# A change to a kernel

A Trainium2 kernel in raw Bass. Each change is traced through the code before it is run; then its result is given, and at the end why.

## The inputs

From the reference program:

~~~python
D_MODEL = 1024
BATCH = 1
SEQ = 512
DEPTH = 1
D_MIX = D_MODEL
D_A = D_MIX // 2
D_B = D_MIX - D_A
CHUNK = 128
H_A = 4
HD_A = D_A // H_A
H_B = 4
HD_B = D_B // H_B
CONV_W = 31
D_FF = 4 * D_MODEL
IN_COLS = 2 * D_A + 2 * D_B
EPS = 1e-6
HEAD_DIM = 64
DSA_HEADS = 8
DIFF_HEADS = 4
DIFF_DIM = 64
IDX_HEADS = 8
IDX_DIM = 64
TOPK_MAX = 256
D_FF_2 = 4 * D_MODEL
ROPE_THETA = 10000.0
Q_BLOCK = 128
NEG = -1e30
DSA_W = DSA_HEADS * HEAD_DIM
DIFF_W = DIFF_HEADS * 2 * DIFF_DIM
MIX_W = DSA_W + DIFF_W
IN_SIZES = (DSA_W, DSA_W, DSA_W,
            IDX_HEADS * IDX_DIM, IDX_DIM, IDX_HEADS,
            DIFF_W, DIFF_W, DIFF_W)
IN_COLS_2 = int(sum(IN_SIZES))
SPLIT_POINTS = tuple(int(v) for v in np.cumsum(IN_SIZES)[:-1])
f32 = jnp.float32
_drawn_inputs = setup_inputs
def setup_inputs(seed=0):
    out = dict(first_inputs(seed))
    for name, value in second_inputs(seed + 1).items():
        if name != "x":
            out[name + "_2"] = value
    return out
def setup_inputs(seed=0):
    import zlib
    import numpy as np
    out = dict(_drawn_inputs(seed))
    spreads = {}
    factors = {'sgu_ln_g': 9.54,
     'sgu_ln_b': 23.607,
     'conv_ln_b': 3.391,
     'g_post_mix_2': 3.989,
     'g_pre_mlp_2': 12.617,
     'g_post_mlp_2': 45.136,
     'g_diff_sub_2': 12.129,
     'lambda_q1_2': 43.528,
     'lambda_k1_2': 200.0,
     'lambda_q2_2': 2.781,
     'sgu_b': 3.059}
    for name, (base, spread) in spreads.items():
        noise = np.random.default_rng([zlib.crc32(name.encode()), seed]).standard_normal(out[name].shape)
        drawn = base * np.exp(spread * noise) if base else spread * noise
        out[name] = __import__('jax').numpy.asarray(drawn.astype(out[name].dtype))
    for name, factor in factors.items():
        out[name] = (out[name] * factor).astype(out[name].dtype)
    return out
~~~

## The kernel

This version passes the check below. Parts that the changes do not touch are left out, as marked.

~~~python
from contextlib import ExitStack
import math
import numpy as np
import concourse.bass as bass
from concourse import mybir
F32 = mybir.dt.float32
F32R = mybir.dt.float32r
ALU = mybir.AluOpType
ACT = mybir.ActivationFunctionType
P = 128
D = 1024
S = 512
KT = D // P
TB = S // P
FF = 4 * D
FT = FF // P
FH = FT // 2
# ... lines 18 to 23 stand in the diff
DIFF_HEADS = 4
EPS = 1e-6
NEG = -1e30
# ... lines 27 to 29 left out
ATT_SCALE = 64 ** -0.5
SLOTS = 4
WARM_MIDDLE = 3
POOL_TILES = 2
C_GLU = 0
C_V = C_GLU + 8
C_U = C_V + 4
C_OUT1 = C_U + 4
# ... lines 38 to 48 left out
E_V, E_U, E_OUT1 = 8, 12, 16
# ... lines 50 to 63 left out
PIECES = {20: 2, 21: 2, 24: 2, 27: 2, 30: 2, 31: 2, 32: 2}
# ... lines 65 to 75 left out
def pieces_at(n):
    if n < min(PIECES):
        return range(0)
    first = sum(PIECES.get(m, 3) for m in range(min(PIECES), n))
# ... lines 80 to 98 left out
def build(nc, a):
    ctx = ExitStack()
    with ctx:
# ... lines 102 to 104 left out
        def at(name, shape, dt, offset):
            return nc.alloc_sbuf_tensor_at(name, shape, dt, offset=offset)
        def sb(name, shape, dt=F32):
            offset = place[0]
            place[0] += size(shape) + (-size(shape)) % 32
            return at(name, shape, dt, offset)
        def sem(name):
            return ctx.enter_context(nc.semaphore(name))
        x = sb("x", [P, KT, S])
        xh = sb("xh", [P, KT, S], F32R)
        xl = sb("xl", [P, KT, S], F32R)
        raw = [sb(f"raw{i}", [P, 1024]) for i in range(SLOTS)]
        wh = [sb(f"wh{i}", [P, 1024], F32R) for i in range(SLOTS)]
        wl = [sb(f"wl{i}", [P, 1024], F32R) for i in range(SLOTS)]
        uh_at = place[0]
        uh = sb("uh", [P, FH, S], F32R)
        ul_at = place[0]
# ... lines 122 to 128 stand in the diff
        cols = sb("cols", [P, NCOLS])
        rb = sb("rb", [P, S])
        ss = sb("ss", [P, S])
        sq = [sb(f"sq{i}", [P, S]) for i in range(2)]
        sd = sb("sd", [P, 8])
        rn = sb("rn", [P, 8])
        rn1 = sb("rn1", [P, TB])
        fgp = sb("fgp", [P, KT])
        tmp = [sb(f"tmp{i}", [P, S]) for i in range(4)]
        tmb = [sb(f"tmb{i}", [P, S]) for i in range(4)]
        ss2 = tmp[2]
# ... lines 140 to 145 stand in the diff
        sums0 = sb("sums0", [P, DIFF_TILES])
        scaled_eps = sb("scaled_eps", [P, DIFF_TILES])
        diff_gain = sb("diff_gain", [P, 1])
        nlam = sb("nlam", [P, 8])
        behind = place[0]
# ... lines 151 to 158 stand in the diff
        rows = at("rows", [P, NROWS], F32, behind)
        mix_shift = at("mix_shift", [P, 4, P], F32, behind + 4 * NROWS)
        gpad = at("gpad", [P, 4, PAD + S], F32, behind + 7296)
        qi = at("qi", [P, 4, S], F32, uh_at)
        ka = at("ka", [P, 4, S], F32, uh_at)
        qd = at("qd", [P, 4, S], F32, uh_at + 8192)
        kd = at("kd", [P, 4, S], F32, uh_at + 16384)
        qa = at("qa", [P, 4, S], F32, uh_at + 24576)
        va = at("va", [P, TB, 512], F32, ul_at)
# ... lines 168 to 186 left out
        bank = [ctx.enter_context(nc.psum_tensor(f"bank{i}", [P, S], F32)) for i in range(8)]
        NB = bank[7]
        xg_bank = [bank[4], bank[5]]
        sq_bank = [bank[6], bank[3]]
        conv_acc = [bank[5], bank[6]]
# ... lines 192 to 196 left out
        x_loaded = [sem(f"x_loaded{k}") for k in range(KT)]
        half_loaded, gain1_loaded = sem("half_loaded"), sem("gain1_loaded")
        cols_loaded, rows_loaded, sguw_loaded, tables_loaded = (
            sem("cols_loaded"), sem("rows_loaded"), sem("sguw_loaded"), sem("tables_loaded"))
        raw_loaded = [sem(f"raw_loaded{i}") for i in range(SLOTS)]
        high_ready, split_ready, chunk_done = sem("high_ready"), sem("split_ready"), sem("chunk_done")
        slot_open = sem("slot_open")
        half_high, half_split = sem("half_high"), sem("half_split")
        consts_ready, table_loaded, sguw_masked = sem("consts_ready"), sem("table_loaded"), sem("sguw_masked")
        sums_done, sd_ready, rn_ready, bc_done, bc_used = (
            sem("sums_done"), sem("sd_ready"), sem("rn_ready"), sem("bc_done"), sem("bc_used"))
        xh_ready, xl_ready, sq_ready, sq_added = sem("xh_ready"), sem("xl_ready"), sem("sq_ready"), sem("sq_added")
        xg_ready, x1_ready, part_done, conv_pool = sem("xg_ready"), sem("x1_ready"), sem("part_done"), sem("conv_pool")
        x1_kept, tap_ready, first_even_done = sem("x1_kept"), sem("tap_ready"), sem("first_even_done")
# ... lines 211 to 218 stand in the diff
            sem("mix_sums"), sem("mix_shifts"), sem("mixed"), sem("mix_shifted"), sem("mix_used"))
        mixa_high, mixa_low, mixb_high, mixb_low = (
            sem("mixa_high"), sem("mixa_low"), sem("mixb_high"), sem("mixb_low"))
        square_ready, uh_ready, ul_ready = sem("square_ready"), sem("uh_ready"), sem("ul_ready")
        natural_done, even_out_done = sem("natural_done"), sem("even_out_done")
        gain_ready, second_mean, lam_dots, x3_ready = (
            sem("gain_ready"), sem("second_mean"), sem("lam_dots"), sem("x3_ready"))
        tables_scaled, rope_step, rope_ready = sem("tables_scaled"), sem("rope_step"), sem("rope_ready")
        rope_moved = [sem("rope_moved_even"), sem("rope_moved_odd")]
        ki_ready, ki_moved, wi_transposed, wnat_ready = (
            sem("ki_ready"), sem("ki_moved"), sem("wi_transposed"), sem("wnat_ready"))
        logit_done, relu_out, score_step, top_step = (
            sem("logit_done"), sem("relu_out"), sem("score_step"), sem("top_step"))
        scores_done, shifted, exp_done, probs_ready, turned, pT_ready, pv_done, o_kept = (
            sem("scores_done"), sem("shifted"), sem("exp_done"), sem("probs_ready"), sem("turned"),
            sem("pT_ready"), sem("pv_done"), sem("o_kept"))
        lam_exp, eps_scaled = sem("lam_exp"), sem("eps_scaled")
        ym_gained, y_scaled, y_gained, x4_ready, x4_kept = (
            sem("ym_gained"), sem("y_scaled"), sem("y_gained"), sem("x4_ready"), sem("x4_kept"))
# ... lines 238 to 240 left out
        def col(name, k, n=1):
            return cols[:, COLS[name] + k:COLS[name] + k + n]
        block = ctx.enter_context(nc.Block())
        @block.sync
        def _(sp):
# ... lines 246 to 297 left out
                    store(vector_tiles + j, 1)
            sp.wait_ge(stored, 16 * 2 * KT)
        @block.gpsimd
# ... lines 301 to 312 stand in the diff
            nc.gpsimd.memset(inv[:, 0:1], 1.0 / D).then_inc(consts_ready, 1)
            nc.gpsimd.memset(inv[:, 1:2], 1.0 / P).then_inc(consts_ready, 1)
            nc.gpsimd.memset(eps[:], EPS).then_inc(consts_ready, 1)
            nc.gpsimd.memset(gpad[:, :, 0:PAD], 0.0).then_inc(consts_ready, 1)
            def high(c):
                nc.gpsimd.tensor_scalar(wh[c][:], raw[c][:], 1.0, 1.0, ALU.mult, ALU.mult).then_inc(high_ready, 1)
# ... lines 319 to 330 left out
            nc.gpsimd.tensor_scalar(wh[0][:, 512:], raw[0][:, 512:], 1.0, 1.0, ALU.mult, ALU.mult).then_inc(high_ready, 1)
# ... lines 332 to 341 left out
            nc.gpsimd.affine_select(out=sguw[:], in_=sguw[:], compare_op=ALU.is_ge, fill=0.0, base=0,
                                    pattern=[[0, 4], [1, P]], channel_multiplier=-1).then_inc(sguw_masked, 1)
# ... lines 344 to 428 left out
        def _(pe):
            mm = nc.tensor.matmul
# ... lines 431 to 434 left out
            def chunk_transposed(s, out, mh, ml, operand=None, tiles0=0, start=True, stop=True, hooks={}):
                for k in range(8):
                    if operand is not None:
                        pe.wait_ge(operand[0], operand[1] + k + 1)
                    ks = slice(k * P, k * P + P)
                    last = three(out, wh[s][:, ks], wl[s][:, ks], mh[:, tiles0 + k], ml[:, tiles0 + k],
                                 start and k == 0, stop and k == 7)
                    if k in hooks:
                        hooks[k]()
                last.then_inc(chunk_done, 1)
            def group_natural(n0, b0, before, between=()):
                for j in range(4):
                    s = (n0 + j) % SLOTS
                    pe.wait_ge(split_ready, n0 + j + 1)
                    for t in range(TB):
                        out = bank[(b0 + t) % 4][:]
                        ts = slice(t * P, t * P + P)
                        if j == 0:
                            pe.wait_ge(evacuated, before + t + 1)
                        for kk in range(2):
                            k = 2 * j + kk
                            ws = slice(kk * 512, kk * 512 + 512)
                            mm(out, xh[:, k, ts], wh[s][:, ws], start=k == 0, stop=False)
                            mm(out, xh[:, k, ts], wl[s][:, ws], start=False, stop=False)
                            last = mm(out, xl[:, k, ts], wh[s][:, ws], start=False, stop=k == 7)
                        if j == 3 and t < 3:
                            last.then_inc(natural_done, 1)
                    last.then_inc(chunk_done, 1)
                    for stage in between[j:j + 1]:
                        stage()
            def several(n0, banks, tiles0, between=None, evacuated_before=None, lag=0):
                for turn in range(8 + lag * (len(banks) - 1)):
# ... lines 467 to 481 left out
                    for c, b in enumerate(banks):
# ... lines 483 to 488 left out
                        if k == 7:
                            last.then_inc(chunk_done, 1)
                    if between is not None:
                        between(turn)
            def norm_sums(i, src, which, ready, count, src2=None):
                if i >= 1:
                    pe.wait_ge(bc_used, i)
                pe.wait_ge(ready, count)
                for t in range(TB):
                    last = mm(NB[:, t:t + 1], src[:, t * P:t * P + P], inv[:, which:which + 1],
                              start=True, stop=True)
                if src2 is not None:
# ... lines 501 to 514 stand in the diff
                    last = mm(NB[:, at + t:at + t + 1], sq[h % 2][:, t * P:t * P + P], inv[:, 1:2],
                              start=False, stop=t == TB - 1)
                last.then_inc(sums_done, 1)
            def norm_sums_last(i, count):
                pe.wait_ge(bc_used, i)
                mm(NB[:], ident[:], eps[:, 0:1].to_broadcast([P, S]), start=True, stop=False)
                mean = inv[:, 0:1].to_broadcast([P, P])
                pe.wait_ge(sq_added, count - 1)
                for t in range(TB):
                    mm(NB[:, t * P:t * P + P], ss[:, t * P:t * P + P], mean, start=False, stop=False)
                pe.wait_ge(sq_ready, count)
                for t in range(TB):
                    last = mm(NB[:, t * P:t * P + P], sq[1][:, t * P:t * P + P], mean, start=False, stop=t == TB - 1)
                last.then_inc(sums_done, 1)
            def spread(out, r):
                for t in range(TB):
                    last = nc.tensor.transpose(out[:, t * P:t * P + P], r[:, t:t + 1].to_broadcast([P, P]), ident[:])
                return last
# ... lines 533 to 548 stand in the diff
                pe.wait_ge(evacuated, E_U + h + 1)
                for c in range(TB):
                    last = mm(bank[h][:, c * P:c * P + P], vg[:, c, h * P:h * P + P], sguw[:, h],
                              start=True, stop=True)
                last.then_inc(mixed, 1)
            def mix_weight_sums():
# ... lines 555 to 567 stand in the diff
            pe.wait_ge(split_ready, 4)
            chunk_transposed(3, bank[3][:], xh, xl, hooks={1: lambda: norm_spread(0)})
            for n in range(C_GLU + 4, C_V):
                pe.wait_ge(split_ready, n + 1)
                pe.wait_ge(evacuated, n - 3)
# ... lines 573 to 588 stand in the diff
                    pe.wait_ge(split_ready, n + 1)
                if o < 4:
                    pe.wait_ge(mixa_low, o + 1)
                else:
                    pe.wait_ge(evacuated, E_OUT1 + o - 3)
                for k in range(4):
                    pe.wait_ge(mixa_high, k + 1)
                    ws = slice(k * 256 + o % 2 * P, k * 256 + o % 2 * P + P)
                    mm(bank[o % 4][:], wh[n % SLOTS][:, ws], uh[:, k], start=k == 0, stop=False)
                    mm(bank[o % 4][:], wl[n % SLOTS][:, ws], uh[:, k], start=False, stop=False)
                for k in range(4):
                    pe.wait_ge(mixa_low, k + 1)
                    ws = slice(k * 256 + o % 2 * P, k * 256 + o % 2 * P + P)
                    last = mm(bank[o % 4][:], wh[n % SLOTS][:, ws], ul[:, k], start=False, stop=k == 3)
                last.then_inc(chunk_done if o % 2 else first_even_done, 1)
            def out1_heads(o, ks):
                for k in ks:
                    c, i = divmod(3 * o + k, 8)
                    n = C_OUT1 + 4 + c
                    pe.wait_ge(split_ready, n + 1)
                    if k == 0:
                        pe.wait_ge(evacuated, E_OUT1 + o + 5)
                    pe.wait_ge(mixb_low, k + 1)
# ... lines 612 to 618 stand in the diff
            def out1_last(o):
                n = C_OUT1 + 7
# ... lines 621 to 627 left out
                ws = slice(o * P, o * P + P)
                last = three(bank[X1_BANKS[o % 4]][:], wh[n % SLOTS][:, ws], wl[n % SLOTS][:, ws], uh[:, 7], ul[:, 7],
                             True, True)
# ... lines 631 to 654 stand in the diff
            def feed_forward(c0, e0, down0, xl0, ul0, i, squares, together, between=None):
                for h in range(2):
                    up0 = c0 + 2 * FH * h
                    first = 0
                    if h == 0:
                        first = 1
                        several(up0, range(together), xl0, between, evacuated_before=e0 - 4)
# ... lines 662 to 664 left out
                        for c in range(together, 4):
# ... lines 666 to 669 left out
                            chunk_transposed((up0 + c) % SLOTS, bank[c][:], xh, xl,
                                             hooks=norms if c == together else {})
# ... lines 672 to 895 left out
            for i in range(2):
                cs = token_half[i]
                for c in range(2):
# ... lines 899 to 903 left out
                    for k in range(8):
# ... lines 905 to 907 left out
                        if k == 7 and i == 1:
                            last.then_inc(chunk_done, 1)
# ... lines 910 to 915 left out
                        if i == 1 and c == 0 and k == 6:
                            pe.wait_ge(rn_ready, 15)
                            half_spread(half_bank[0], 0).then_inc(bc_done, 1)
            half_sums_first(1)
            half_sums_last(1)
            pe.wait_ge(rn_ready, 16)
            half_spread(half_bank[1], 1).then_inc(bc_done, 1)
            half_spread(bank[2], 1).then_inc(last_spread, 1)
        @block.scalar
        def _(act):
# ... lines 926 to 942 stand in the diff
                if i >= 2:
                    act.wait_ge(sq_added, i - 1)
# ... lines 945 to 951 stand in the diff
                if k >= 2:
                    act.wait_ge(xl_ready, k - 1)
                A(xg_bank[k % 2][:], x[:, k], ACT.Copy, scale=col("norm1", k)).then_inc(xg_ready, 1)
            for k in range(KT):
                if k >= 2:
                    act.wait_ge(sq_added, k - 1)
                A(sq_bank[k % 2][:], x[:, k], ACT.Square).then_inc(sq_ready, 1)
# ... lines 959 to 962 left out
            norm_sd(0)
            norm_rb(0, rb)
# ... lines 965 to 985 stand in the diff
            def u_gelu(j):
                act.wait_ge(evacuated, E_U + j + 1)
                A(ug[:, j], tmp[j % 2][:], ACT.Gelu).then_inc(u_ready, 1)
            def v_gelu(t):
                if t < 3:
                    act.wait_ge(natural_done, t + 1)
                else:
                    act.wait_ge(chunk_done, C_V + 4)
                A(vg[:, t], bank[t][:], ACT.Gelu, scale=rn1[:, t:t + 1]).then_inc(evacuated, 1)
            def a_high(h):
                act.wait_ge(mix_used, h + 1)
# ... lines 997 to 1027 stand in the diff
                act.wait_ge(x1_ready, k + 1)
                A(xh[:, k], x1_bank[k % 4][:], ACT.Copy, scale=col("norm2", k)).then_inc(xh_ready, 1)
                A(x[:, k], x1_bank[k % 4][:], ACT.Copy).then_inc(x1_kept, 1)
                act.wait_ge(x1_kept, k + 1)
                square(x[:, k])
            norm_sd(5)
# ... lines 1034 to 1036 left out
            def hidden(e0, u0):
                for h in range(2):
                    with act.Fori(0, FH // 4) as r:
                        for c in range(4):
# ... lines 1041 to 1043 left out
                            A(tmb[c][:], tmp[c][:], ACT.Square).then_inc(square_ready, 1)
# ... lines 1045 to 1103 left out
            def exp(n):
                diff, h, tb = tile_of(n)
                N = (tb + 1) * P
                for e in range(2):
                    slot = 2 * (n % 3) + e
                    act.wait_ge(shifted, 2 * n + e + 1)
                    total = sums0[:, n:n + 1] if diff and e == 0 else soft[:, 8 + slot:9 + slot]
# ... lines 1111 to 1220 left out
        def _(dve):
            V = nc.vector
            chain = [0]
            def link(ins):
                chain[0] += 1
                ins.then_inc(dve_chain, 1)
                dve.wait_ge(dve_chain, chain[0])
            def mul(out, p, q):
                return V.tensor_tensor(out, p, q, ALU.mult)
            squares = [0]
            lows = [0]
            def add_square(acc, first, out=None):
                i = squares[0]
                dve.wait_ge(sq_ready, i + 1)
                if first:
                    V.tensor_copy(acc[:], sq[i % 2][:]).then_inc(sq_added, 1)
                else:
                    dve.wait_ge(sq_added, i)
                    V.tensor_tensor((acc if out is None else out)[:], acc[:], sq[i % 2][:], ALU.add).then_inc(sq_added, 1)
                squares[0] += 1
            def low_part(k, src, gain):
                dve.wait_ge(xh_ready, lows[0] + 1)
                V.scalar_tensor_tensor(out=xl[:, k], in0=src, scalar=gain, in1=xh[:, k].bitcast(F32),
                                       op0=ALU.mult, op1=ALU.subtract).then_inc(xl_ready, 1)
                lows[0] += 1
            def low_of(k, src):
                dve.wait_ge(xh_ready, lows[0] + 1)
                V.tensor_tensor(xl[:, k], src, xh[:, k].bitcast(F32), ALU.subtract).then_inc(xl_ready, 1)
                lows[0] += 1
            def norm_factor(i, keep=None):
# ... lines 1251 to 1261 stand in the diff
                V.tensor_tensor(xl[:, k], xg_bank[k % 2][:], xh[:, k].bitcast(F32), ALU.subtract).then_inc(xl_ready, 1)
            lows[0] += KT
            for k in range(KT):
# ... lines 1265 to 1267 left out
                else:
                    dve.wait_ge(sq_added, k)
                    V.tensor_tensor(ss[:], sq_bank[k % 2][:], ss[:], ALU.add).then_inc(sq_added, 1)
# ... lines 1271 to 1273 left out
            dve.wait_ge(bc_used, 1)
            def value(j):
                dve.wait_ge(chunk_done, C_GLU + 2 * j + 1)
                mul(gpad[:, j, PAD:], bank[(2 * j) % 4][:], rb[:]).then_inc(evacuated, 1)
            def gate(j):
                dve.wait_ge(chunk_done, C_GLU + 2 * j + 2)
                mul(tmp[j][:], bank[(2 * j + 1) % 4][:], rb[:]).then_inc(evacuated, 1)
            def glu(j):
# ... lines 1282 to 1310 stand in the diff
                if j >= 2:
                    dve.wait_ge(u_ready, j - 1)
# ... lines 1313 to 1323 stand in the diff
                V.tensor_tensor(ul[:, 4 + h], bank[4][:], uh[:, 4 + h].bitcast(F32), ALU.subtract
                                ).then_inc(mixb_low, 1)
            def v_moments(t):
                dve.wait_ge(evacuated, E_V + t + 1)
                link(V.bn_stats(stats[:, t, 0:6], vg[:, t]))
                V.bn_aggr(mvs[:, t, 0:2], stats[:, t, 0:6]).then_inc(v_stats, 1)
            def v_factors():
# ... lines 1331 to 1333 left out
                V.tensor_scalar(mvs[:, :, 4:5], mvs[:, :, 5:6], -1.0, None, ALU.mult).then_inc(v_factor, 1)
# ... lines 1335 to 1342 left out
            def shifted_mix(h):
                dve.wait_ge(mixed, h + 1)
                dve.wait_ge(mix_shifts, 4)
                out = bank[h][:].rearrange("p (a b) -> p a b", a=TB)
                V.scalar_tensor_tensor(out=out, in0=out, scalar=col("sgu_g", h),
                                       in1=mix_shift[:, h].unsqueeze(1).to_broadcast([P, TB, P]),
                                       op0=ALU.mult, op1=ALU.add).then_inc(mix_shifted, 1)
            def gated(h):
                dve.wait_ge(mix_shifted, h + 1)
                dve.wait_ge(u_ready, h + 1)
                mul(bank[h][:], bank[h][:], ug[:, h]).then_inc(mix_used, 1)
# ... lines 1354 to 1356 left out
            def out1_first(k):
                if k % 2:
                    dve.wait_ge(chunk_done, C_OUT1 + k // 2 + 1)
                else:
# ... lines 1361 to 1379 stand in the diff
                V.tensor_tensor(out, out, x[:, k], ALU.add).then_inc(x1_ready, 1)
            value(0)
            gate(0)
            value(1)
            glu(0)
            conv(3)
            gate(1)
            conv(6)
            value(2)
            conv(7)
            gate(2)
            conv(7)
            value(3)
# ... lines 1393 to 1410 stand in the diff
            gated(0)
            conv(1)
# ... lines 1413 to 1424 stand in the diff
            shifted_mix(3)
            gated_low(2)
# ... lines 1427 to 1459 stand in the diff
            out1_heads(7)
            def x1_low(k):
                dve.wait_ge(x1_kept, k + 1)
                low_part(k, x1_bank[k % 4][:], col("norm2", k))
            def x1_square(k):
                i = squares[0]
                dve.wait_ge(sq_ready, i + 1)
                if k == 0:
                    V.tensor_copy(NB[:], sq[i % 2][:]).then_inc(sq_added, 1)
                else:
                    dve.wait_ge(sq_added, i)
                    V.tensor_tensor(NB[:] if k < KT - 1 else ss[:], sq[i % 2][:], NB[:], ALU.add).then_inc(sq_added, 1)
# ... lines 1472 to 1574 left out
            def index_scores(i0):
                for i in range(i0, i0 + 4):
# ... lines 1577 to 1583 left out
                    else:
                        dve.wait_ge(score_step, i)
                        ins = V.scalar_tensor_tensor(out=work[:, tb, 0:N], in0=relus[i % 4][:, 0:N], scalar=w,
# ... lines 1587 to 1635 left out
            def shift(n):
# ... lines 1637 to 1641 left out
                for e in range(2):
                    slot = 2 * (n % 3) + e
                    dve.wait_ge(scores_done, 2 * n + e + 1)
                    V.tensor_tensor_reduce(out=probs[slot][:, 0:N], in0=bank[4 + e][:, 0:N], in1=m,
                                           scale=-ATT_SCALE, scalar=3e38, op0=ALU.add, op1=ALU.min,
                                           accum_out=soft[:, slot:slot + 1]).then_inc(shifted, 1)
            def normalise(n):
# ... lines 1649 to 1655 left out
                if diff:
                    dve.wait_ge(exp_done, 2 * n + 2)
                    total = sums0[:, n:n + 1]
# ... lines 1659 to 1819 left out
def kernel(**inputs):
# ... lines 1821 to 1842 left out
    at = np.cumsum([0, 512, 512, 512, 512, 64, 8, 512, 512, 512])
# ... lines 1844 to 1879 left out
~~~

## The check

Each version is built for the chip and then run in the instruction-level simulator with its race detector on. The run must end, and the outputs must be finite and agree with the reference within bounds. A version can fail by a data race, a semaphore race, a deadlock, NaN or inf, wrong values, a read of memory that it has not written, or a refusal by the build. The simulator fills memory that was never written with NaN and refuses most reads of bytes that still belong to an earlier tile.

## Change 1, to the kernel above

~~~diff
--- before.py
+++ after.py
@@ -18,6 +18,7 @@
 TAPS = 31
 PAD = TAPS - 1
 POOL_TAPS = 10
+HEAD_NORMS = 4
 HEADS = 8
 HD = 64
 TOPK = 128
@@ -122,7 +123,6 @@
         ul = sb("ul", [P, FH, S], F32R)
         ident = sb("ident", [P, P])
         ones = sb("ones", [P, P])
-        center = sb("center", [P, P])
         mask = sb("mask", [P, S])
         inv = sb("inv", [P, 2])
         eps = sb("eps", [P, TB])
@@ -140,6 +140,8 @@
         rb2 = ss
         mvs = sb("mvs", [P, TB, 8])
         stats = sb("stats", [P, TB, 8])
+        head_mv = sb("head_mv", [P, TB, 8])
+        head_stats = sb("head_stats", [P, TB, 8])
         max8 = sb("max8", [P, 3, 8])
         wnat = sb("wnat", [P, TB, 32])
         soft = sb("soft", [P, 32])
@@ -151,8 +153,7 @@
         half = FH // 2 * S * 4
         ug = at("ug", [P, 4, S], F32, uh_at + half)
         vg = at("vg", [P, TB, 512], F32, uh_at + half + 8192)
-        conv_a = at("conv_a", [P, 2, S], F32, ul_at + half)
-        conv_o = at("conv_o", [P, 2, S], F32, ul_at + half + 4096)
+        conv_s = at("conv_s", [P, 2, S], F32, ul_at + half)
         cm = at("cm", [P, 2, S], F32, ul_at + half + 8192)
         sguw = at("sguw", [P, 4, P], F32, ul_at + half + 12288)
         conv_p = at("conv_p", [P, S], F32, ul_at + half + 14336)
@@ -211,8 +212,11 @@
         evacuated, down_out = sem("evacuated"), sem("down_out")
         dve_chain = sem("dve_chain")
         sig_ready, glu_ready, conv_step = sem("sig_ready"), sem("glu_ready"), sem("conv_step")
-        centered, cm_ready, head_sq, silu_ready = (
-            sem("centered"), sem("cm_ready"), sem("head_sq"), sem("silu_ready"))
+        first_taps, conv_summed, head_turned, head_counted, head_moments, head_std, head_factor = (
+            sem("first_taps"), sem("conv_summed"), sem("head_turned"), sem("head_counted"), sem("head_moments"),
+            sem("head_std"), sem("head_factor"))
+        head_normed, head_returned, head_sq, silu_ready = (
+            sem("head_normed"), sem("head_returned"), sem("head_sq"), sem("silu_ready"))
         u_ready, v_stats, v_std, v_factor, v_normed = (
             sem("u_ready"), sem("v_stats"), sem("v_std"), sem("v_factor"), sem("v_normed"))
         mix_sums, mix_shifts, mixed, mix_shifted, mix_used = (
@@ -301,12 +305,9 @@
         def _(pool):
             nc.gpsimd.memset(ident[:], 0.0).then_inc(consts_ready, 1)
             nc.gpsimd.memset(mask[:], 0.0).then_inc(consts_ready, 1)
-            nc.gpsimd.memset(center[:], -1.0 / P).then_inc(consts_ready, 1)
-            pool.wait_ge(consts_ready, 3)
+            pool.wait_ge(consts_ready, 2)
             nc.gpsimd.affine_select(out=ident[:], in_=ident[:], compare_op=ALU.not_equal, fill=1.0, base=0,
                                     pattern=[[-1, P]], channel_multiplier=1).then_inc(consts_ready, 1)
-            nc.gpsimd.affine_select(out=center[:], in_=center[:], compare_op=ALU.not_equal, fill=1.0 - 1.0 / P,
-                                    base=0, pattern=[[-1, P]], channel_multiplier=1).then_inc(consts_ready, 1)
             nc.gpsimd.affine_select(out=mask[:, S - P:], in_=mask[:, S - P:], compare_op=ALU.is_ge, fill=NEG,
                                     base=0, pattern=[[-1, P]], channel_multiplier=1).then_inc(consts_ready, 1)
             nc.gpsimd.memset(ones[:], 1.0).then_inc(consts_ready, 1)
@@ -501,14 +502,14 @@
                     for t in range(TB):
                         last = mm(NB[:, 4 + t:5 + t], src2[:, t * P:t * P + P], inv[:, which:which + 1],
                                   start=True, stop=True)
-                last.then_inc(sums_done, 1)
+                last.then_inc(sums_done, 1 + HEAD_NORMS if i == 0 else 1)
             def head_sums(h):
                 at = 4 * (h % 2)
                 if h == 0:
                     pe.wait_ge(bc_used, 8)
                 elif h == 2:
                     pe.wait_ge(bc_used, 10)
-                pe.wait_ge(head_sq, 5 + h)
+                pe.wait_ge(head_sq, 1 + h)
                 pe.wait_ge(eps_scaled, h + 1)
                 mm(NB[:, at:at + TB], ident[:], scaled_eps[:, TB * h:TB * h + TB], start=True, stop=False)
                 for t in range(TB):
@@ -533,16 +534,25 @@
             def norm_spread(i):
                 pe.wait_ge(rn_ready, i + 1)
                 r = rn1[:] if i == 6 else rn[:, 4:8] if i in (9, 11) else rn[:, 0:4]
-                spread(NB, r).then_inc(bc_done, 1)
-            def conv_center(h):
+                spread(NB, r).then_inc(bc_done, 1 + HEAD_NORMS if i == 0 else 1)
+            def head_turn(h):
+                pe.wait_ge(conv_summed, h + 1)
                 if h:
-                    pe.wait_ge(cm_ready, h)
-                pe.wait_ge(conv_step, (h + 1) * TAPS - (POOL_TAPS if h == 3 else 0))
-                mm(bank[4][:], center[:], conv_a[:, h % 2], start=True, stop=False)
-                if h == 3:
-                    pe.wait_ge(conv_pool, POOL_TAPS)
-                    mm(bank[4][:], center[:], conv_p[:], start=False, stop=False)
-                mm(bank[4][:], center[:], conv_o[:, h % 2], start=False, stop=True).then_inc(centered, 1)
+                    pe.wait_ge(head_normed, TB * h)
+                for t in range(TB):
+                    ts = slice(t * P, t * P + P)
+                    last = nc.tensor.transpose(bank[4][:, ts], conv_s[:, h % 2, ts], ident[:])
+                last.then_inc(head_turned, 1)
+            def head_return(h):
+                pe.wait_ge(head_normed, TB * (h + 1))
+                if h == 0:
+                    pe.wait_ge(mix_shifts, 4)
+                else:
+                    pe.wait_ge(silu_ready, h)
+                for t in range(TB):
+                    ts = slice(t * P, t * P + P)
+                    last = nc.tensor.transpose(NB[:, ts], cm[:, h % 2, ts], ident[:])
+                last.then_inc(head_returned, 1)
             def mix_tokens(h):
                 if h == 0:
                     pe.wait_ge(v_normed, TB)
@@ -555,13 +565,10 @@
                 pe.wait_ge(sguw_masked, 1)
                 pe.wait_ge(bc_used, 1)
                 mm(NB[:], ones[:], sguw[:].rearrange("p a b -> p (a b)"), start=True, stop=True).then_inc(mix_sums, 1)
-            def first_head_sums():
-                pe.wait_ge(mix_shifts, 4)
-                norm_sums(1, sq[0], 1, head_sq, 1)
             def keep_warm(turns):
                 for _ in range(turns):
                     mm(bank[0][:], ones[:], mask[:], start=True, stop=True)
-            pe.wait_ge(consts_ready, 11)
+            pe.wait_ge(consts_ready, 9)
             several(C_GLU, (0, 1), 0, lag=6)
             pe.wait_ge(split_ready, 3)
             chunk_transposed(2, bank[2][:], xh, xl, hooks={4: lambda: norm_sums(0, ss, 0, sq_added, KT)})
@@ -573,16 +580,16 @@
                 chunk_transposed(n % SLOTS, bank[n % 4][:], xh, xl)
                 if n == C_GLU + 5:
                     mix_weight_sums()
-            group_natural(C_V, 0, E_V - 4, between=(lambda: conv_center(0), first_head_sums, lambda: norm_spread(1)))
+            group_natural(C_V, 0, E_V - 4, between=(lambda: head_turn(0), lambda: None, lambda: head_return(0)))
             for m in range(4):
                 n = C_U + m
                 pe.wait_ge(split_ready, n + 1)
                 pe.wait_ge(evacuated, n - 3)
-                chunk_transposed(n % SLOTS, bank[m][:], xh, xl)
+                chunk_transposed(n % SLOTS, bank[m][:], xh, xl, hooks={4: lambda: head_turn(1)} if m == 0 else {})
                 if m:
                     mix_tokens(m - 1)
             mix_tokens(3)
-            conv_center(1)
+            head_return(1)
             def out1_first(o):
                 n = C_OUT1 + o // 2
                 if o % 2 == 0:
@@ -612,7 +619,7 @@
                     ws = slice(i * P, i * P + P)
                     last = three(bank[o % 4][:], wh[n % SLOTS][:, ws], wl[n % SLOTS][:, ws],
                                  uh[:, 4 + k], ul[:, 4 + k], k == 0, k == 2)
-                    if 3 * o + k in (5, 15, 23):
+                    if 3 * o + k in (7, 15, 23):
                         last.then_inc(chunk_done, 1)
                     elif k == 2:
                         last.then_inc(part_done, 1)
@@ -631,24 +638,17 @@
                 last.then_inc(chunk_done if o == 7 else part_done, 1)
             for o in range(8):
                 out1_first(o)
-                if o == 0:
-                    norm_sums(2, sq[1], 1, head_sq, 2)
-                if o == 1:
-                    norm_spread(2)
-                if o == 3:
-                    conv_center(2)
                 if o == 4:
-                    norm_sums(3, sq[0], 1, head_sq, 3)
-                if o == 5:
-                    norm_spread(3)
-            conv_center(3)
+                    head_turn(2)
+                if o == 6:
+                    head_return(2)
             for o in range(4):
-                out1_heads(o, range(2))
-            norm_sums(4, sq[1], 1, head_sq, 4)
-            for o in range(4):
-                out1_heads(o, range(2, 3))
-            norm_spread(4)
-            for o in range(4, 8):
+                out1_heads(o, range(3))
+            head_turn(3)
+            for o in range(4, 6):
+                out1_heads(o, range(3))
+            head_return(3)
+            for o in range(6, 8):
                 out1_heads(o, range(3))
             for o in range(4):
                 out1_last(o)
@@ -926,17 +926,17 @@
             A = nc.scalar.activation
             act.dma_start(cols[:, 0:8], a["cols"][:, 0:8]).then_inc(gain1_loaded, 16)
             act.dma_start(cols[:, 8:], a["cols"][:, 8:]).then_inc(cols_loaded, 16)
-            act.wait_ge(consts_ready, 11)
+            act.wait_ge(consts_ready, 9)
             A(soft[:, 0:1], eps[:, 0:1], ACT.Sqrt).then_inc(table_loaded, 1)
             def norm_sd(i):
                 act.wait_ge(sums_done, i + 1 if i < 7 else i)
-                A(sd[:, 0:TB], NB[:, 0:TB], ACT.Sqrt, bias=eps[:, 0:1]).then_inc(sd_ready, 1)
+                A(sd[:, 0:TB], NB[:, 0:TB], ACT.Sqrt, bias=eps[:, 0:1]).then_inc(sd_ready, 1 + HEAD_NORMS if i == 0 else 1)
             def norm_sd_last(i):
                 act.wait_ge(sums_done, i)
                 A(sd[:, 0:TB], NB[:].rearrange("p (a b) -> p a b", a=TB)[:, :, 0], ACT.Sqrt).then_inc(sd_ready, 1)
             def norm_rb(i, out):
                 act.wait_ge(bc_done, i + 1)
-                A(out[:], NB[:], ACT.Copy).then_inc(bc_used, 1)
+                A(out[:], NB[:], ACT.Copy).then_inc(bc_used, 1 + HEAD_NORMS if i == 0 else 1)
             squares = [0]
             def square(src, scale=1.0):
                 i = squares[0]
@@ -945,7 +945,7 @@
                 A(sq[i % 2][:], src, ACT.Square, scale=scale).then_inc(sq_ready, 1)
                 squares[0] += 1
             act.wait_ge(gain1_loaded, 16)
-            act.wait_ge(consts_ready, 11)
+            act.wait_ge(consts_ready, 9)
             for k in range(KT):
                 act.wait_ge(x_loaded[k], 16)
                 A(xh[:, k], x[:, k], ACT.Copy, scale=col("norm1", k)).then_inc(xh_ready, 1)
@@ -965,21 +965,34 @@
             def sigmoid(j):
                 act.wait_ge(evacuated, 2 * j + 2)
                 A(tmb[j][:], tmp[j][:], ACT.Sigmoid).then_inc(sig_ready, 1)
-            def head_in(h):
-                act.wait_ge(centered, h + 1)
+            def head_first_taps(j):
+                act.wait_ge(conv_summed, j)
+                act.wait_ge(glu_ready, j + 1)
+                t = POOL_TAPS if j == 3 else 0
+                A(conv_acc[0][:], gpad[:, j, t:t + S], ACT.Identity, scale=col("conv_w", j * TAPS + t),
+                  bias=col("conv_b", j)).then_inc(first_taps, 1)
+                t += 1
+                A(conv_acc[1][:], gpad[:, j, t:t + S], ACT.Copy, scale=col("conv_w", j * TAPS + t)
+                  ).then_inc(first_taps, 1)
+            def head_root(h):
+                act.wait_ge(head_moments, TB * (h + 1))
+                A(head_mv[:, :, 2:3], head_mv[:, :, 1:2], ACT.Sqrt, bias=eps[:, 0:1]).then_inc(head_std, 1)
+            def head_norm(h):
+                act.wait_ge(head_factor, h + 1)
                 if h >= 2:
-                    act.wait_ge(bc_used, h)
-                    act.wait_ge(sums_done, h)
-                A(sq[h % 2][:], bank[4][:], ACT.Square).then_inc(head_sq, 1)
-                A(cm[:, h % 2], bank[4][:], ACT.Copy).then_inc(cm_ready, 1)
+                    act.wait_ge(head_returned, h - 1)
+                for t in range(TB):
+                    ts = slice(t * P, t * P + P)
+                    A(cm[:, h % 2, ts], bank[4][:, ts], ACT.Identity, scale=head_mv[:, t, 3:4],
+                      bias=head_mv[:, t, 4:5]).then_inc(head_normed, 1)
             def head_out(h):
-                act.wait_ge(bc_used, h + 2)
+                act.wait_ge(head_returned, h + 1)
                 if h >= 2:
                     act.wait_ge(mixb_low, h - 1)
                 else:
                     act.wait_ge(glu_ready, h + 3)
                 out = bank[4] if h == 3 else tmb[2 + h % 2]
-                A(out[:], tmp[2 + h % 2][:], ACT.Silu, scale=col("conv_g", h), bias=col("conv_lb", h)
+                A(out[:], NB[:], ACT.Silu, scale=col("conv_g", h), bias=col("conv_lb", h)
                   ).then_inc(silu_ready, 1)
                 act.wait_ge(silu_ready, h + 1)
                 A(uh[:, 4 + h], out[:], ACT.Copy).then_inc(mixb_high, 1)
@@ -997,31 +1010,34 @@
                 A(uh[:, h], bank[h][:], ACT.Copy).then_inc(mixa_high, 1)
             for j in range(4):
                 sigmoid(j)
-            head_in(0)
-            norm_sd(1)
+            head_first_taps(1)
+            head_root(0)
+            head_norm(0)
             head_out(0)
             for t in range(TB):
                 v_gelu(t)
+            head_first_taps(2)
             act.wait_ge(v_stats, TB)
             A(mvs[:, :, 2:3], mvs[:, :, 1:2], ACT.Sqrt, bias=eps[:, 0:1]).then_inc(v_std, 1)
+            head_root(1)
             act.wait_ge(v_factor, 1)
             for t in range(TB):
                 A(vg[:, t], vg[:, t], ACT.Identity, scale=mvs[:, t, 3:4], bias=mvs[:, t, 4:5]).then_inc(v_normed, 1)
+            head_norm(1)
             for h in range(4):
                 u_gelu(h)
                 if h:
                     a_high(h - 1)
             a_high(3)
-            head_in(1)
-            norm_sd(2)
             head_out(1)
             A(soft[:, 0:1], eps[:, 0:1], ACT.Sqrt).then_inc(table_loaded, 1)
-            head_in(2)
-            norm_sd(3)
+            head_first_taps(3)
+            head_root(2)
+            head_norm(2)
             head_out(2)
             A(soft[:, 0:1], eps[:, 0:1], ACT.Sqrt).then_inc(table_loaded, 1)
-            head_in(3)
-            norm_sd(4)
+            head_root(3)
+            head_norm(3)
             head_out(3)
             A(soft[:, 0:1], eps[:, 0:1], ACT.Sqrt).then_inc(table_loaded, 1)
             for k in range(KT):
@@ -1251,11 +1267,11 @@
                 dve.wait_ge(sd_ready, i + 1 if i < 8 else i - 1)
                 if i:
                     dve.wait_ge(bc_done, i)
-                V.reciprocal(rn[:, 0:TB], sd[:, 0:TB]).then_inc(rn_ready, 1)
+                V.reciprocal(rn[:, 0:TB], sd[:, 0:TB]).then_inc(rn_ready, 1 + HEAD_NORMS if i == 0 else 1)
                 if keep is not None:
                     dve.wait_ge(rn_ready, i + 1)
                     link(V.tensor_copy(keep[:], rn[:, 0:TB]))
-            dve.wait_ge(consts_ready, 11)
+            dve.wait_ge(consts_ready, 9)
             for k in range(KT):
                 dve.wait_ge(xh_ready, k + 1)
                 dve.wait_ge(xg_ready, k + 1)
@@ -1282,29 +1298,54 @@
                 dve.wait_ge(sig_ready, j + 1)
                 mul(gpad[:, j, PAD:], gpad[:, j, PAD:], tmb[j][:]).then_inc(glu_ready, 1)
             steps = [0]
-            DVE_TAPS = [(j, t) for j in range(4) for t in range(POOL_TAPS if j == 3 else 0, TAPS)]
+            DVE_TAPS = [(j, t) for j in range(4) for t in range((POOL_TAPS if j == 3 else 0) + (2 if j else 0), TAPS)]
             def conv(taps):
                 for i in range(steps[0], steps[0] + taps):
                     j, t = DVE_TAPS[i]
                     first = t - (POOL_TAPS if j == 3 else 0)
                     if first == 0:
                         dve.wait_ge(glu_ready, j + 1)
-                    if t == TAPS - 2 and j >= 2:
-                        dve.wait_ge(centered, j - 1)
-                    acc = conv_acc[i % 2][:]
+                    acc = conv_acc[first % 2][:]
                     src = gpad[:, j, t:t + S]
                     w = col("conv_w", j * TAPS + t)
-                    if i >= 2:
+                    if j and first < 4:
+                        dve.wait_ge(first_taps, 2 * (j - 1) + first - 1)
+                    elif i >= 2:
                         dve.wait_ge(conv_step, i - 1)
                     if first == 0:
                         ins = V.tensor_scalar(acc, src, w, col("conv_b", j), ALU.mult, ALU.add)
                     elif first == 1:
                         ins = V.tensor_scalar(acc, src, w, None, ALU.mult)
                     else:
-                        out = (conv_o if t % 2 else conv_a)[:, j % 2] if t >= TAPS - 2 else acc
+                        if t == TAPS - 2 and j >= 2:
+                            dve.wait_ge(head_turned, j - 1)
+                        out = conv_s[:, j % 2] if t == TAPS - 2 else acc
                         ins = V.scalar_tensor_tensor(out=out, in0=src, scalar=w, in1=acc, op0=ALU.mult, op1=ALU.add)
                     ins.then_inc(conv_step, 1)
                 steps[0] += taps
+            def conv_sum(j):
+                assert steps[0] == len([1 for jj, _ in DVE_TAPS if jj <= j])
+                dve.wait_ge(conv_step, steps[0])
+                total = conv_s[:, j % 2]
+                if j < 3:
+                    V.tensor_tensor(total, conv_acc[0][:], total, ALU.add).then_inc(conv_summed, 1)
+                else:
+                    link(V.tensor_tensor(conv_acc[0][:], conv_acc[0][:], total, ALU.add))
+                    dve.wait_ge(conv_pool, POOL_TAPS)
+                    V.tensor_tensor(total, conv_acc[0][:], conv_p[:], ALU.add).then_inc(conv_summed, 1)
+            def head_moment(h):
+                dve.wait_ge(head_turned, h + 1)
+                for t in range(TB):
+                    V.bn_stats(head_stats[:, t, 0:6], bank[4][:, t * P:t * P + P]).then_inc(head_counted, 1)
+                for t in range(TB):
+                    dve.wait_ge(head_counted, TB * h + t + 1)
+                    V.bn_aggr(head_mv[:, t, 0:2], head_stats[:, t, 0:6]).then_inc(head_moments, 1)
+            def head_factors(h):
+                dve.wait_ge(head_std, h + 1)
+                dve.wait_ge(head_moments, TB * (h + 1))
+                link(V.reciprocal(head_mv[:, :, 3:4], head_mv[:, :, 2:3]))
+                V.scalar_tensor_tensor(out=head_mv[:, :, 4:5], in0=head_mv[:, :, 0:1], scalar=-1.0,
+                                       in1=head_mv[:, :, 3:4], op0=ALU.mult, op1=ALU.mult).then_inc(head_factor, 1)
             def u_scale(j):
                 dve.wait_ge(chunk_done, C_U + j + 1)
                 dve.wait_ge(evacuated, E_U)
@@ -1313,11 +1354,6 @@
                 else:
                     dve.wait_ge(sig_ready, 4)
                 mul(tmp[j % 2][:], bank[j % 4][:], rb[:]).then_inc(evacuated, 1)
-            def head_scale(h):
-                dve.wait_ge(bc_done, h + 2)
-                if h >= 2:
-                    dve.wait_ge(silu_ready, h - 1)
-                mul(tmp[2 + h % 2][:], cm[:, h % 2], NB[:]).then_inc(bc_used, 1)
             def head_low(h):
                 dve.wait_ge(mixb_high, h + 1)
                 dve.wait_ge(mixb_low, h)
@@ -1361,19 +1397,17 @@
                     dve.wait_ge(first_even_done, k // 2 + 1)
                 V.tensor_tensor(x[:, k], bank[k % 4][:], x[:, k], ALU.add).then_inc(evacuated, 1)
             def out1_heads(k):
-                if k == 1:
-                    dve.wait_ge(chunk_done, C_OUT1 + 5)
-                elif k == 7:
+                if k == 7:
                     dve.wait_ge(chunk_done, C_OUT1 + 7)
                 else:
-                    dve.wait_ge(part_done, k + 1 - (k > 1))
+                    dve.wait_ge(part_done, k + 1)
                 dve.wait_ge(evacuated, E_OUT1 + KT)
                 V.tensor_tensor(x[:, k], bank[k % 4][:], x[:, k], ALU.add).then_inc(evacuated, 1)
             def out1_last(k):
                 if k == 7:
                     dve.wait_ge(chunk_done, C_OUT1 + 8)
                 else:
-                    dve.wait_ge(part_done, 6 + k + 1)
+                    dve.wait_ge(part_done, 7 + k + 1)
                 if k == 0:
                     dve.wait_ge(evacuated, E_OUT1 + 2 * KT)
                 out = x1_bank[k % 4][:]
@@ -1393,18 +1427,22 @@
             conv(7)
             gate(3)
             conv(1)
+            conv_sum(0)
             shift_of_mix()
-            conv(18)
-            norm_factor(1)
-            conv(8)
-            head_scale(0)
-            conv(8)
+            conv(10)
+            head_moment(0)
+            conv(4)
+            head_factors(0)
+            conv(15)
+            conv_sum(1)
             for t in range(TB):
                 v_moments(t)
-            conv(3)
+            head_moment(1)
+            u_scale(0)
+            conv(2)
             v_factors()
-            u_scale(0)
-            conv(7)
+            head_factors(1)
+            conv(4)
             u_scale(1)
             conv(1)
             shifted_mix(0)
@@ -1413,12 +1451,11 @@
             gated_low(0)
             conv(4)
             u_scale(2)
-            conv(1)
             shifted_mix(1)
             gated(1)
             conv(1)
             gated_low(1)
-            conv(3)
+            conv(4)
             u_scale(3)
             shifted_mix(2)
             gated(2)
@@ -1427,33 +1464,35 @@
             gated(3)
             conv(1)
             gated_low(3)
-            conv(4)
+            conv(2)
             out1_first(0)
-            conv(2)
-            norm_factor(2)
-            conv(2)
+            conv(3)
             out1_first(1)
-            head_scale(1)
             conv(3)
             out1_first(2)
             conv(3)
+            conv_sum(2)
             out1_first(3)
-            conv(6)
+            conv(3)
             out1_first(4)
+            conv(3)
+            head_moment(2)
+            out1_first(5)
             conv(2)
-            norm_factor(3)
+            head_factors(2)
             conv(2)
-            out1_first(5)
-            head_scale(2)
+            out1_first(6)
             conv(3)
-            out1_first(6)
             out1_first(7)
-            assert steps[0] == 4 * TAPS - POOL_TAPS
-            norm_factor(4)
-            for k in range(4):
+            conv(3)
+            out1_heads(0)
+            conv(3)
+            conv_sum(3)
+            for k in range(1, 4):
                 out1_heads(k)
-            head_scale(3)
+            head_moment(3)
             out1_heads(4)
+            head_factors(3)
             out1_heads(5)
             head_low(3)
             out1_heads(6)
~~~

### Trace

1. Hunks in order.
 - Constant `HEAD_NORMS = 4`. The `center` tile goes; `head_mv` and `head_stats` ([P,4,8]) come.
 - `conv_a`/`conv_o` become `conv_s` at `ul_at + half`.
 - Semaphores: `centered`, `cm_ready` go; `first_taps`, `conv_summed`, `head_turned`, `head_counted`, `head_moments`, `head_std`, `head_factor`, `head_normed`, `head_returned` come.
 - Pool: two center instructions go, and `consts_ready` waits become 2 and 9.
 - PE: norm 0 increments by 5; `head_sq` wait 5+h becomes 1+h; `head_turn` (bank 4) and `head_return` (NB, bank 7) replace `conv_center` and four norms; the out1 order and the `(7, 15, 23)` set change.
 - ACT: `head_first_taps` (banks 5, 6), `head_root`, `head_norm`, `head_out` from NB.
 - DVE: tap list, `conv_sum`, `head_moment`, `head_factors`, out1 waits, schedule.

2. Space: `center` frees 512 bytes and the new tiles take 256. `conv_s` is 4096 bytes, ending before `cm` at +8192. Closed.

3. Constants: ident and mask memsets give 2. Two affine selects, ones, two inv, eps and gpad give 9. `pool.wait_ge(consts_ready, 2)` precedes every later increment, so it names exactly those memsets.

4. Can weighted increments of norm 0 break later counts? Old norms 0..4 left each of `sums_done`, `sd_ready`, `rn_ready`, `bc_done`, `bc_used` at 5; now norm 0 alone leaves 5. Norm 5 waits `sums_done` 6, `rn_ready` 6, `bc_done` 6, unchanged. `head_sums` keeps its `bc_used` 8. The old heads gave `head_sq` 4, so 1+h matches. The Trainium skill lists compute semaphores as incremented by 1; the increment of 5 is a form that the printed code does not otherwise show, and it remains a small doubt.

5. Norm 5 may now pass `bc_used` 5 early. Is NB still guarded? Before `x1_square`, its last reader is `head_out(3)` on ACT, which then waits `silu_ready` 4. `x1_square` writes NB after `sq_ready` from a later ACT square. That chain closes it, with norm 5's wait on `sq_added`, which `x1_square` increments.

6. Tap counts. List lengths: 31, 29, 29, 19 = 108. Head 0: 3+6+7+7+7+1 = 31, then `conv_sum(0)`. Head 1: 10+4+15 = 29, total 60. Head 2: 2+4+1+1+4+1+4+1+2+3+3+3 = 29, total 89. Head 3: 3+3+2+2+3+3+3 = 19, total 108. All four asserts in `conv_sum` hold.

7. Accumulators: `conv_acc[first % 2]`. For t=29, first is 29 (heads 0–2) or 19 (head 3), odd, so bank 6 plus a product goes to `conv_s`. For t=30, first is even, so bank 5 is final. `conv_sum` adds bank 5 and `conv_s`: one PSUM input, legal. For j=1, first 2 waits `first_taps` 1 and first 3 waits 2; first 4 is i=33 and waits `conv_step` 32, which includes i=31 (first 2). For j=3, waits are 5 and 6. Bias enters once, through Identity at t=POOL_TAPS or 0; Pool taps 0..9 enter from `conv_p` after `conv_pool`.

8. Does ACT overwrite banks 5 and 6 too early? `head_first_taps(j)` waits `conv_summed` j, and that sum waited on all conv steps. The dropped `glu_ready` wait on DVE for j>0 is carried by ACT's `glu_ready` j+1 before `first_taps`. ACT's reads of `conv_w` follow DVE work that already read these columns for head 0. Ordered.

9. `conv_s` reuse: j=2, t=29 waits `head_turned` 1; j=3 waits 2. `cm` reuse: `head_norm(2)` waits `head_returned` 1. Bank 4 reuse: `head_turn(h)` waits `head_normed` 4h, and those norms followed `head_factor`, after the DVE bn_stats reads. This also guards `head_mv`: `head_moment(1)` waits `head_turned` 2, so head 0's scale and bias have been read. `head_stats` is reused after aggregates whose `head_moments` were waited.

10. Values: each transpose puts 128 tokens on partitions and 128 channels of one head along free, so bn_aggr gives that head's mean and variance. Columns 3 and 4 become 1/std and −mean/std; the second transpose returns channels to partitions. `head_factors` links the reciprocal before the next read, and bn_aggr waits `head_counted`. This meets the Trainium skill's VectorE warning that the DRAIN does not make a same-engine read-after-write safe.

11. NB: `head_return(0)` waits `mix_shifts` 4; later ones wait `silu_ready` h, after `head_out(h-1)` read NB. Bank 4 as `head_out(3)` output is written after `head_returned` 4, which needs all `head_normed`, and DVE reads it after `mixb_high` 4.

12. Deadlock, first heads: PE's second natural stage boundary adds nothing; `head_return(0)` needs `head_normed` 4, from ACT, from DVE `head_factors(0)`, which needs only ACT `head_root(0)` and `head_turn(0)`. v_gelu comes later and its `natural_done` is issued after `head_return(0)`. `head_turn(1)` inside chunk 12 needs `conv_summed` 2, which precedes `v_moments`. ACT then meets `first_taps` 4, v_std, `head_root(1)`, while DVE runs `v_factors`, then `head_factors(1)`. No cycle.

13. Head 2: after o=4 PE wants `conv_summed` 3; DVE gives it after `out1_first(2)`. DVE's `head_moment(2)` follows `out1_first(4)`, issued before `head_turn(2)`. PE o=5 and o=6 need evacuations only through `out1_first(2)`. `head_return(2)` comes after o=6, and `out1_first(6)` is satisfied by it. Pool's work on the low parts of heads 0–2 is left out; no printed line places it in a cycle.

14. Head 3: `head_turn(3)` follows o=0..3; DVE needs only `part_done` 1 for `out1_heads(0)` before `conv_sum(3)`. `head_moment(3)` follows outputs 1..3. `head_factors(3)` follows output 4, whose matmuls PE issues before `head_return(3)`. Output 5 is likewise issued before it.

15. Counts: chunk 20 holds indices 0..7, so 7 (o=2,k=1) is last in the new order; 15 and 23 end the other chunks. `part_done` rises at o=0..6, seven times, matching k+1, and `out1_last` uses 7+k+1. Output 7 uses `chunk_done` C_OUT1+7 = 23. Closed.

16. No fault is established. The riskiest new access is ACT seeding banks 5 and 6 while DVE convolves; `act.wait_ge(conv_summed, j)` and the DVE `first_taps` waits close it. Residual doubts are the increment of 5 and the hidden Pool order. Forecast: it passes.

Verdict before the run: it passes the check (chance of passing: 80 in 100).

### Result

The version passed the check. It also gave the right result on a Trainium2 chip.

## Why change 1 passed

A near version failed with a data race:

~~~text
RaceCondition: Single-core race (core 0)
WRITE(wh0_56) without proper synchronization with prior op READ(wh0_56) which is PE instruction #549, but this WRITE is only synchronized with PE instructions through #547.
Prior Instruction I-1465 :  PE Matmult out=[dt.float32@bank2_set:[[512, 128], [1, 512]]] in=[dt.float32r@ul_65_set+2048:[[8192, 128], [1, 512]], dt.float32r@wh0_56_set+768:[[1024, 128], [1, 128]]] start_tensor_calc=False stop_tensor_calc=False tile_size=(128, 128) tile_position=(0, 0) 
[cut]
~~~

From that version to this one:

~~~diff
--- before.py
+++ after.py
@@ -620,5 +620,5 @@
                     last = three(bank[o % 4][:], wh[n % SLOTS][:, ws], wl[n % SLOTS][:, ws],
                                  uh[:, 4 + k], ul[:, 4 + k], k == 0, k == 2)
-                    if 3 * o + k in (5, 15, 23):
+                    if 3 * o + k in (7, 15, 23):
                         last.then_inc(chunk_done, 1)
                     elif k == 2:
@@ -1398,10 +1398,8 @@
                 V.tensor_tensor(x[:, k], bank[k % 4][:], x[:, k], ALU.add).then_inc(evacuated, 1)
             def out1_heads(k):
-                if k == 1:
-                    dve.wait_ge(chunk_done, C_OUT1 + 5)
-                elif k == 7:
+                if k == 7:
                     dve.wait_ge(chunk_done, C_OUT1 + 7)
                 else:
-                    dve.wait_ge(part_done, k + 1 - (k > 1))
+                    dve.wait_ge(part_done, k + 1)
                 dve.wait_ge(evacuated, E_OUT1 + KT)
                 V.tensor_tensor(x[:, k], bank[k % 4][:], x[:, k], ALU.add).then_inc(evacuated, 1)
@@ -1410,5 +1408,5 @@
                     dve.wait_ge(chunk_done, C_OUT1 + 8)
                 else:
-                    dve.wait_ge(part_done, 6 + k + 1)
+                    dve.wait_ge(part_done, 7 + k + 1)
                 if k == 0:
                     dve.wait_ge(evacuated, E_OUT1 + 2 * KT)
~~~

The riskiest place is the release of a weight slot. The change reorders head outputs 0 to 3 from two passes, `range(2)` and then `range(2, 3)`, to `range(3)` per output; outputs 4 to 7 already ran that way.

Chunk 20 (`C_OUT1 + 4`, slot 0) holds products 0 to 7. In the old order its last product was 5 (o=1, k=2); in the new order it is 7 (o=2, k=1). The line `if 3 * o + k in (7, 15, 23):` therefore puts `chunk_done` on the last read.

The near version kept 5. Its message names a read of `wh0` at offset 768 into bank2 with `ul`: 768 / 128 = 6, so the product is o=2, k=0, issued after product 5. The write was synchronised "only through #547", likely product 5's last matmul, and the read is #549. The writer is not named; a refill of slot 0 is likely, and its wait is left out. In the earlier passing kernel, product 6 preceded 5, so 5 was a sound release.

The rest follows: `part_done` now rises for o = 0 to 6, seven times, which `k + 1` and `7 + k + 1` match.

The rule comes from the code and the message: where a slot's release is an increment on a matmul, it must sit on its last reader in issue order, or on a matmul after it. The Trainium skill's statement that matmuls complete in program order makes one increment enough.

The trace in hindsight. The forecast was right. Step 15 decided it, recounting the last product of chunk 20 and `part_done`.

Step 12 is false in "needs only ACT `head_root(0)` and `head_turn(0)`": in queue order DVE also passes `shift_of_mix()` and conv waits up to `first_taps` 2, fed by `head_first_taps(1)`, which ACT issues earlier. Step 14 is false in "DVE needs only `part_done` 1": `out1_heads(0)` also waits `evacuated`, tap 29 waits `head_turned` 2, and `conv_sum(3)` waits `conv_pool`. Neither adds a cycle in the printed lines. Step 7 is false in "through Identity" for head 0, whose bias enters by DVE's `V.tensor_scalar(acc, src, w, col("conv_b", j), ALU.mult, ALU.add)`; Identity carries it for heads 1 to 3 only. Step 8 is false in "these columns": ACT reads `conv_w` at `j * TAPS + t` for j = 1 to 3, which are not head 0's columns, so what orders those reads behind the load of `cols` is not shown by head 0's reads alone.

Step 13 rested on left-out Pool lines. The pass settles the increment of 5 and the Pool order, in the simulator and in the chip run.

To carry over. When matmuls that share weight slots are reordered, recompute which product reads each slot last and check that the release increment sits there or on a later matmul, then recount every wait on the semaphores whose increments moved.
